# A change to a kernel

A Trainium2 kernel in raw Bass. Each change is traced through the code before it is run; then its result is given, and at the end why.

## The inputs

From the reference program:

~~~python
D_MODEL = 4096
BATCH = 1
SEQ = 256
DEPTH = 1
DEC_BATCH = 1
DEC_SEQ = 32
PAST_LEN = 128
CHUNK = 64
N_META = 16
EPS = 1e-6
V_HEAD = 128
QK_NOPE = 128
QK_ROPE = 64
Q_LORA = 1536
KV_LORA = 512
MLA_HEADS = (D_MODEL // 2) // V_HEAD
MLA_WIDTH = MLA_HEADS * V_HEAD
ATTN_SCALE = (QK_NOPE + QK_ROPE) ** -0.5
ROPE_THETA = 10000.0
Q_BLOCK = 128
ML_DV = 512
ML_DQK = 256
ML_HEADS = (D_MODEL // 2) // ML_DV
ML_WIDTH = ML_HEADS * ML_DV
ML_BLOCK = 16
D_MIX = MLA_WIDTH + ML_WIDTH
OFF_CQ = 0
OFF_CKV = OFF_CQ + Q_LORA
OFF_KPE = OFF_CKV + KV_LORA
OFF_MQ = OFF_KPE + QK_ROPE
OFF_MK = OFF_MQ + ML_HEADS * ML_DQK
OFF_MV = OFF_MK + ML_HEADS * ML_DQK
OFF_MO = OFF_MV + ML_WIDTH
OFF_MI = OFF_MO + ML_WIDTH
OFF_MF = OFF_MI + ML_HEADS
OFF_ZA = OFF_MF + ML_HEADS
OFF_ZB = OFF_ZA + MLA_WIDTH
IN_COLS = OFF_ZB + ML_WIDTH
kernel_name = 'hymba_mla_mlstm_streaming_step'
_drawn_inputs = setup_inputs
def setup_inputs(seed: int = 0) -> dict:
    key = jax.random.key(seed)
    ks = jax.random.split(key, 24)
    nrm = lambda k, shape, s=1.0: s * jax.random.normal(k, shape, jnp.float32)
    gain = lambda k, shape: 1.0 + 0.02 * jax.random.normal(k, shape, jnp.float32)
    return {
        'x_prompt': nrm(ks[0], (BATCH, SEQ, D_MODEL)),
        'x_sample': nrm(ks[1], (DEC_BATCH, DEC_SEQ, D_MODEL)),
        'cache_ckv': nrm(ks[2], (DEC_BATCH, PAST_LEN, KV_LORA)),
        'cache_kpe': nrm(ks[3], (DEC_BATCH, PAST_LEN, QK_ROPE)),
        'state_C': nrm(ks[4], (DEC_BATCH, ML_HEADS, ML_DQK, ML_DV), 0.1),
        'state_n': nrm(ks[5], (DEC_BATCH, ML_HEADS, ML_DQK), 0.5),
        'state_m': nrm(ks[6], (DEC_BATCH, ML_HEADS)),
        'meta_tokens': nrm(ks[7], (N_META, D_MODEL)),
        'norm_gain': gain(ks[8], (D_MODEL,)),
        'w_in': nrm(ks[9], (D_MODEL, IN_COLS), D_MODEL ** -0.5),
        'b_igate': nrm(ks[10], (ML_HEADS,), 0.1),
        'b_fgate': 3.0 + nrm(ks[11], (ML_HEADS,), 0.1),
        'q_a_norm': gain(ks[12], (Q_LORA,)),
        'w_q_up': nrm(ks[13], (Q_LORA, MLA_HEADS * (QK_NOPE + QK_ROPE)), Q_LORA ** -0.5),
        'q_nope_norm': gain(ks[14], (QK_NOPE,)),
        'q_rope_norm': gain(ks[15], (QK_ROPE,)),
        'kv_a_norm': gain(ks[16], (KV_LORA,)),
        'k_rope_norm': gain(ks[17], (QK_ROPE,)),
        'w_kv_up': nrm(ks[18], (KV_LORA, MLA_HEADS * (QK_NOPE + V_HEAD)), KV_LORA ** -0.5),
        'k_nope_norm': gain(ks[19], (QK_NOPE,)),
        'ml_out_norm': gain(ks[20], (ML_HEADS, ML_DV)),
        'w_out': nrm(ks[21], (D_MIX, D_MODEL), D_MIX ** -0.5),
    }
def setup_inputs(seed=0):
    import zlib
    import numpy as np
    out = dict(_drawn_inputs(seed))
    spreads = {}
    factors = {'q_a_norm': 8.0,
     'q_nope_norm': 8.0,
     'q_rope_norm': 8.0,
     'kv_a_norm': 2.787,
     'k_rope_norm': 2.83,
     'k_nope_norm': 8.0,
     'ml_out_norm': 8.0}
    for name, (base, spread) in spreads.items():
        noise = np.random.default_rng([zlib.crc32(name.encode()), seed]).standard_normal(out[name].shape)
        drawn = base * np.exp(spread * noise) if base else spread * noise
        out[name] = __import__('jax').numpy.asarray(drawn.astype(out[name].dtype))
    for name, factor in factors.items():
        out[name] = (out[name] * factor).astype(out[name].dtype)
    return out
~~~

## The kernel

This version passes the check below. Parts that the changes do not touch are left out, as marked.

~~~python
from contextlib import ExitStack
import concourse.bass as bass
import numpy as np
from concourse import mybir
D_MODEL = 4096
SEQ, DEC, PAST, N_META = 256, 32, 128, 16
KV_LORA, Q_LORA, ROPE = 512, 1536, 64
MLA_HEADS, NOPE, V_HEAD = 16, 128, 128
ML_HEADS, DQK, DV = 4, 256, 512
OFF_CQ = 0
OFF_CKV = OFF_CQ + Q_LORA
OFF_KPE = OFF_CKV + KV_LORA
# ... lines 13 to 19 left out
EPS = 1e-6
# ... lines 21 to 23 left out
P = 128
NT = N_META + SEQ + DEC
NQ = SEQ + DEC
NKV = NT + PAST
C_SAMPLE = N_META + SEQ
KT = D_MODEL // P
KQ = Q_LORA // P
KC = KV_LORA // P
TOK = [(0, 128), (128, 128), (256, 48)]
TAIL = C_SAMPLE - 256
X_TOK = [(0, 112), (112, 96), (208, 96)]
WIDE = 72
NKX = NKV + N_META
PROB = [(0, N_META + P), (256, C_SAMPLE), (560, NKX - 256)]
# ... lines 38 to 40 left out
MLW = [(0, 288), (288, 176), (464, 48)]
# ... lines 42 to 50 stand in the diff
NAR_UNITS = 8
U_PAIR = U_NAR + NAR_UNITS
PAIR_UNITS = KQ + KC
U_ML = U_PAIR + (MLA_HEADS // 2) * PAIR_UNITS
# ... lines 55 to 63 stand in the diff
    ("bulk0", 1, (2, 2, 2, 1, 1, 1, 1, 1)),
# ... lines 65 to 83 left out
BASE = bank_base()
# ... lines 85 to 91 stand in the diff
_n = 0
for _name, _w in CONST_PARTS:
# ... lines 94 to 99 stand in the diff
    t = np.zeros((P, CONST_COLS), np.float32)
    def part(name):
# ... lines 102 to 107 stand in the diff
            part("rot")[64 * b + 32 + f, 64 * b + f] = -1.0
            part("rot")[64 * b + f, 64 * b + 32 + f] = 1.0
# ... lines 110 to 115 left out
    part("cos")[:] = np.tile(np.cos(ang), (4, 1))
    part("sin")[:] = np.tile(np.sin(ang), (4, 1))
# ... lines 118 to 121 left out
    for (c0, rows), (at, width) in zip(TOK, MLW):
# ... lines 123 to 126 left out
    barred = np.zeros((3, NQ + NKX), np.float32)
    for r, (q0, q1, k0) in enumerate(((0, CHUNK, N_META + CHUNK), (P, P + CHUNK, N_META + P + CHUNK), (SEQ, NQ, 256))):
# ... lines 129 to 137 stand in the diff
    ds = bass.ds
    ctx = ExitStack()
    with ctx:
        def keep(stack):
            return lambda name, shape, dt=f32: stack.enter_context(nc.sbuf_tensor(name, shape, dt))
        def sem(name):
            return ctx.enter_context(nc.semaphore(name))
        sb = keep(ctx)
        raw = sb("raw", [P, RAW_SLOTS, 1024])
        whi = sb("whi", [P, HL_SLOTS, 512], f32r)
        wlo = sb("wlo", [P, HL_SLOTS, 512], f32r)
# ... lines 149 to 154 stand in the diff
        def c(name, rows=P):
            a, w = CONST_AT[name]
            return con[0:rows, a:a + w]
        ident, blockones, ones, rot, dup = c("ident"), c("blockones"), c("ones"), c("rot"), c("dup", 72)
        cosT, sinT = c("cos"), c("sin")
        px = ExitStack()
# ... lines 161 to 171 stand in the diff
        cqhi = sb2("cqhi", [P, KQ, NQ], f32r)
# ... lines 173 to 183 left out
        rsb = sb2("rsb", [P, 3 * NQ])
        rope1 = sb2("rope1", [P, NT])
        rope2 = sb2("rope2", [P, NT])
# ... lines 187 to 195 left out
        ckvf = sb2("ckvf", [P, KC, NT])
# ... lines 197 to 200 left out
        rs3 = rsb[:, :].rearrange("p (t n) -> p t n", t=3)
# ... lines 202 to 204 left out
        orow = vt[:, :, :].rearrange("p a b -> p (a b)")
# ... lines 206 to 211 stand in the diff
        mask = sb3("mask", [P, 512])
        kws = sb3("kws", [P, 4, DQK])
        vtok = sb3("vtok", [P, 3, DV])
        E = sb3("E", [P, 512])
# ... lines 216 to 222 stand in the diff
        emcol = sb3("emcol", [P, 3, ML_HEADS])
        wi = sb3("wi", [P, DEC])
# ... lines 225 to 232 left out
        dsb = sb3("dsb", [P, 3])
        dinv = sb3("dinv", [P, 3])
# ... lines 235 to 240 stand in the diff
        mkT = mkT_[:, 0:2 * NT].rearrange("p (d n) -> p d n", d=2)
        mvT = keep(pm)("mvT", [P, 4, NT])
        pm.close()
        sg = sb3("sg", [P, 4, NQ])
        gt = sb3("gt", [P, 4, NQ])
# ... lines 246 to 258 left out
        bank = [ctx.enter_context(nc.psum_tensor(f"bank{b}", [P, 512], f32)) for b in range(8)]
        full = [sem(f"bank{b}_full") for b in range(8)]
        free = [sem(f"bank{b}_free") for b in range(8)]
        raw_in = [sem(f"raw{s}_in") for s in range(RAW_SLOTS)]
# ... lines 263 to 272 stand in the diff
            "ckv_squares", "ckv_summed", "ckv_rstd", "ckv_normed", "ckv_hi", "ckv_lo"))
        cache_in = sem("cache_in")
        kp_sq, kp_rs, kp_c, kp_a, kp_n = (sem(n) for n in (
            "kpe_squares", "kpe_rstd", "kpe_cos", "kpe_added", "kpe_normed"))
        kp_st, rope_zero, qn_zero, barred_in, kp_rows, ck_out, ck_tail_out, kp_out = (sem(n) for n in (
# ... lines 278 to 288 left out
        nml_s, nml_d, wt_p, wt_d, wt_x, wt_m, wi_d, dec_d, kws_d = (sem(n) for n in (
            "nML_prompt", "nML_sample", "wtmp_prompt", "wtmp_sample", "wtmp_exp", "wtmp_masked", "wi_done",
            "decay_done", "kws_done"))
        qw_z, qw_d = sem("qw_zero"), sem("qw_done")
        C0_in, Cp_out, Cs_out = sem("C0_in"), sem("C_prompt_out"), sem("C_sample_out")
# ... lines 294 to 300 stand in the diff
        w_in_t = w_in.rearrange("(k p) c -> p k c", p=P)
# ... lines 302 to 307 left out
        def _(sp):
            def load(b, slot, dst, src):
                if not isinstance(b, int) or b >= RAW_SLOTS:
                    sp.wait_ge(lo_done, 2 * b - 2 * RAW_SLOTS + 2)
                sp.dma_start(dst, src).then_inc(raw_in[slot], 16)
            def group(b0, col, src=w_in_t, blocks=KT // 2, width=512, first=0):
                for n in range(first, blocks):
# ... lines 315 to 323 stand in the diff
            for n in range(NAR_UNITS // 2):
                b = U_NAR // 2 + n
                dst = raw[:, n % RAW_SLOTS, 0:8 * 72].rearrange("p (k c) -> p k c", k=8)
                load(b, n % RAW_SLOTS, dst[:, :, 0:ROPE], w_in_t[:, 8 * n:8 * n + 8, OFF_KPE:OFF_KPE + ROPE])
                load(b, n % RAW_SLOTS, dst[:, :, ROPE:72], w_in_t[:, 8 * n:8 * n + 8, OFF_MI:OFF_MI + 8])
            def pair(b0, n):
                for m in range(KQ // 2):
                    s = m % RAW_SLOTS
                    dst = raw[:, s, 0:768].rearrange("p (k c) -> p k c", k=2)
# ... lines 333 to 367 left out
        def landed(before, local, extra=0, dmas=1):
# ... lines 369 to 372 left out
        def parts(local, width):
            src, hi, lo = raw_unit(local, width), whi[:, local % HL_SLOTS, 0:width], wlo[:, local % HL_SLOTS, 0:width]
# ... lines 375 to 379 left out
        def steps(n, now, after, hooks=lambda k: None):
            for k in range(n):
                if k + AHEAD < n:
                    now(k + AHEAD)
                elif after is not None:
                    after(k + AHEAD - n)
# ... lines 386 to 399 stand in the diff
                if not (isinstance(u, int) and u < HL_SLOTS):
                    act.wait_ge(unit_used, u - HL_SLOTS + 2)
# ... lines 402 to 437 stand in the diff
                nc.scalar.activation(xhi[:, k, :], bank[b][:, 0:NT], ACT.Copy,
                                     scale=G[:, G_X + k:G_X + k + 1]).then_inc(xhi_d, 1)
            def cq_evict(i):
                for ct in (0, 2):
                    act.wait_ge(full[ct], use("cq", ct, 0, i) + 1)
                    nc.scalar.copy(cqraw[:, ds(i * 4 + ct, 1), :], bank[ct][:, 0:NQ]).then_inc(free[ct], 1)
            for k in range(4):
                x_tile(k)
                if k == 1:
# ... lines 447 to 461 stand in the diff
                    act.wait_ge(cq_n, t + 1)
                    nc.scalar.copy(cqhi[:, t, :], cqraw[:, t, :]).then_inc(cq_hi, 1)
            def narrow_units(k):
                unit(U_NAR + k, k, landed(T_NAR, k, 0, 2), 288)
            def pair_units(n):
                def split(k):
# ... lines 468 to 476 stand in the diff
                act.wait_ge(free[bank_no], used + 1)
                nc.scalar.activation(dst, dst, ACT.Exp, scale=-0.5).then_inc(done, 1)
# ... lines 479 to 560 left out
            for j in range(0, 6):
                steps(PAIR_UNITS, pair_units(j + 1), pair_units(j + 2), attention("step", j, j))
                v_evict("step", j, j + 1)
# ... lines 564 to 581 stand in the diff
                    act.wait_ge(ml_zero, 1)
                    R = rows
                    nc.scalar.activation(R["mrow"][:, 0:NT], R["xf"][:, 0:NT], ACT.Abs).then_inc(r_abs, 1)
                    act.wait_ge(r_abs, 1)
                    nc.scalar.activation(R["mrow"][:, 0:NT], R["mrow"][:, 0:NT], ACT.Exp, scale=-1.0).then_inc(r_e, 1)
                    act.wait_ge(r_e, 1)
                    nc.scalar.activation(R["mrow"][:, 0:NT], R["mrow"][:, 0:NT], ACT.Ln, bias=1.0).then_inc(r_l, 1)
                if k == 12:
                    act.wait_ge(r_v, 11)
                    act.wait_ge(full[7], use("rows", 7) + 1)
                    for t, (_, n) in enumerate(MQT):
# ... lines 593 to 599 stand in the diff
                        act.wait_ge(full[4], use(phase, 4, 0, i) + 1)
                        nc.scalar.copy(Mb[:, :], bank[4][:, 0:NT + 1]).then_inc(free[4], 1)
                        act.wait_ge(free[4], use(phase, 4, 0, i) + 1)
                        act.wait_ge(nml_d, h + 1)
                        nc.scalar.activation(wi[:, :], Mb[:, C_SAMPLE:NT], ACT.Exp, scale=-1.0,
                                             bias=Mb[:, NT:NT + 1]).then_inc(wi_d, 1)
                        nc.scalar.activation(decay[:, :], Mb[:, NT:NT + 1], ACT.Exp,
                                             bias=nML[:, 1:2]).then_inc(dec_d, 1)
# ... lines 608 to 641 left out
            for h in range(0, 3):
# ... lines 643 to 659 stand in the diff
            gate("gate0", 0, 0)
# ... lines 661 to 665 left out
            def mix(t):
                src = attnT[:, t, :] if t < 16 else hT[:, t - 16, :]
# ... lines 668 to 696 left out
# ... lines 697 to 718 stand in the diff
                b = 4 + k % 4
                dve.wait_ge(xhi_d, k + 1)
                stt(xlo[:, k, :], bank[b][:, 0:NT], G[:, G_X + k:G_X + k + 1], xhi[:, k, :].bitcast(f32),
                    ALU.mult, ALU.subtract).then_inc(free[b], 1)
            def cq_evict(i):
                for ct in (1, 3):
                    dve.wait_ge(full[ct], use("cq", ct, 0, i) + 1)
                    nc.vector.tensor_copy(cqraw[:, ds(i * 4 + ct, 1), :], bank[ct][:, 0:NQ]).then_inc(free[ct], 1)
            for k in range(4):
                x_tile(k)
                if k < AHEAD:
# ... lines 730 to 738 stand in the diff
            ts_(rotq[:, :], rot, gsc[:, 1:2], None, ALU.mult).then_inc(gsc_d, 1)
# ... lines 740 to 749 stand in the diff
# ... lines 750 to 755 left out
# ... lines 756 to 764 stand in the diff
                    for t in range(KC):
                        stt(ckvf[:, t, :], ckvf[:, t, :], G[:, G_KVA + t:G_KVA + t + 1], rs2[:, 0, 0:NT],
                            ALU.mult, ALU.mult).then_inc(ck_n, 1)
                if k == 6:
# ... lines 769 to 774 left out
# ... lines 775 to 781 stand in the diff
                        dve.wait_ge(ck_hi, t + 2)
                        tt(cklo[:, t, 0:NT], ckvf[:, t, :], ckhi[:, t, 0:NT].bitcast(f32),
# ... lines 784 to 880 left out
            steps(PAIR_UNITS, pair_units(7), big_units(U_ML), attention("step", 6, 6))
# ... lines 882 to 897 stand in the diff
                return nc.vector.tensor_tensor_scan(dst[:, a:b], data[:, a:b], other[:, a:b], init, op[0], op[1])
# ... lines 899 to 921 left out
                    nc.vector.tensor_copy(R["Mrow"][:, NT:NT + 1], gate_b[:, 2:3]).then_inc(r_v, 1)
# ... lines 923 to 1018 left out
            for h in range(0, 3):
                qk = big_units(U_ML + 2 * KT + h * (2 * KT))
                v = big_units(U_ML + 3 * KT + h * (2 * KT))
                steps(KT, qk, v, mlstm("ml", h, h))
                qk_evict("ml", h, h + 1)
                steps(KT, v, big_units(U_ML + 4 * KT + h * (2 * KT)))
                mv_evict("ml", 1, h, h + 1)
# ... lines 1026 to 1033 stand in the diff
                odd, even, after = (big_units(U_GATE + n * KT + g * (2 * KT)) for n in (1, 2, 3))
                steps(KT, odd, even)
# ... lines 1036 to 1038 left out
            def mix(t):
                dve.wait_ge(mix_hi, t + 1)
                src = attnT[:, t, :] if t < 16 else hT[:, t - 16, :]
# ... lines 1042 to 1079 left out
        def _(pe):
            mm, tr = nc.tensor.matmul, nc.tensor.transpose
# ... lines 1082 to 1089 left out
            def fill(phase, b, nth=0, i=0):
# ... lines 1091 to 1106 stand in the diff
                n = NT - c0
                for k in range(KT):
                    pe.wait_ge(lo_done, u + k + 1)
                    if ready is not None:
                        pe.wait_ge(ready, k + 1)
                    if x_ready:
                        pe.wait_ge(free[4 + k % 4], use("x", 4 + k % 4, k // 4) + 1)
                    for ct in range(4):
                        if k == 0:
                            fill(phase, b0 + ct, nth, i)
                        s = slice(ct * P, ct * P + P)
                        skip = N_META if ct < queries else 0
                        mc = slice(0, NQ) if a_hi is mhi else slice(c0 + skip, NT)
                        ins = mm3(bank[b0 + ct][:, skip:n], whi[:, k % HL_SLOTS, s], wlo[:, k % HL_SLOTS, s],
                                  a_hi[:, k, mc], a_lo[:, k, mc], k == 0, k == KT - 1, k == 0 and ct == 0)
                        if k == KT - 1:
                            ins.then_inc(full[b0 + ct], 1)
                    if k < KT - 1:
                        ins.then_inc(unit_used, 1)
                    hooks(k)
# ... lines 1127 to 1134 stand in the diff
                    if t == 0:
# ... lines 1136 to 1487 left out
        def _(pool):
# ... lines 1489 to 1508 stand in the diff
            for b in range(4, 8):
                pool.wait_ge(full[b], use("cq", b))
# ... lines 1511 to 1516 stand in the diff
            pool.wait_ge(rope_zero, 4)
            for h, r in ((0, 64), (1, 0)):
                pool.dma_start(qpm[h][r:r + 3, 0:NQ], barred[:, 0:NQ]).then_inc(barred_in, 16)
                pool.dma_start(kpe2[h][r:r + 3, :], barred[:, NQ:NQ + NKX]).then_inc(barred_in, 16)
# ... lines 1521 to 1614 left out
            with pool.Fori(0, 3) as h:
                mlstm("ml", h, h)
# ... lines 1617 to 1642 stand in the diff
                pool.dma_start(xres[:, 1, :], x_prompt[0, 128:256, cs]).then_inc(xres_in, 16)
                pool.dma_start(xres[0:DEC, 2, :], x_sample[0, :, cs]).then_inc(xres_in, 16)
# ... lines 1645 to 1669 left out
def kernel(**inputs):
    import concourse.bacc as bacc
    from concourse.bass_utils import run_bass_kernel_spmd
    nc = bacc.Bacc("TRN2", target_bir_lowering=False, num_devices=1)
# ... lines 1674 to 1680 stand in the diff
# ... lines 1681 to 1686 left out
~~~

## The check

Each version is built for the chip and then run in the instruction-level simulator with its race detector on. The run must end, and the outputs must be finite and agree with the reference within bounds. A version can fail by a data race, a semaphore race, a deadlock, NaN or inf, wrong values, a read of memory that it has not written, or a refusal by the build. The simulator fills memory that was never written with NaN and refuses most reads of bytes that still belong to an earlier tile.

## Change 1, to the kernel above

~~~diff
--- before.py
+++ after.py
@@ -42,9 +42,9 @@
 RAW_SLOTS = 4
 HL_SLOTS = 4
 AHEAD = HL_SLOTS - 1
-X_ORDER = (2, 0, 1)
-XH = (slice(0, D_MODEL // 2), slice(D_MODEL // 2, D_MODEL))
-X_PARTS = 4
+X_BLOCKS = [(0, 512), (512, 1024), (1024, 2048), (2048, 3072), (3072, 4096)]
+X_PIECES = (4, 2, 4, 2, 2)
+SQ_PARTS = 4
 U_CQ = 0
 U_CKV = U_CQ + 3 * KT
 U_NAR = U_CKV + KT
@@ -55,9 +55,9 @@
 U_GATE = U_ML + ML_HEADS * 2 * KT
 U_OUT = U_GATE + 12 * KT
 PHASES = [
-    ("gain", 1, (0, 0, 0, 0, 1, 0, 0, 0)),
     ("x", 1, (0, 0, 0, 0, 8, 8, 8, 8)),
     ("cq", 3, (1, 1, 1, 1, 0, 0, 0, 0)),
+    ("rms", 1, (0, 0, 0, 0, 1, 0, 0, 0)),
     ("ckv", 1, (1, 1, 1, 1, 1, 0, 0, 0)),
     ("narrow", 1, (1, 0, 0, 0, 0, 0, 0, 0)),
     ("latent", 1, (0, 0, 0, 0, 2, 2, 3, 3)),
@@ -85,7 +85,7 @@
 def use(phase, bank, nth=0, i=0):
     before, uses = BASE[phase]
     return before[bank] + nth + i * uses[bank]
-CONST_PARTS = [("ident", 128), ("blockones", 128), ("ones", 128), ("rot", 128), ("dup", 128),
+CONST_PARTS = [("ident", 128), ("perm", 112), ("blockones", 128), ("ones", 128), ("rot", 128), ("dup", 128),
                ("cos", NT), ("sin", NT),
                ("rowmask", 4)]
 CONST_AT = {}
@@ -94,6 +94,7 @@
     CONST_AT[_name] = (_n, _w)
     _n += _w
 CONST_COLS = _n
+CONST_FIRST = 128 + 112
 G_X, G_QA, G_KVA, G_MLO, G_QN, G_KN, G_QR, G_KR, G_N0 = 0, 32, 44, 48, 64, 65, 66, 67, 68
 G_ROWS = 76
 def shape_constants():
@@ -102,6 +103,7 @@
         a, w = CONST_AT[name]
         return t[:, a:a + w]
     part("ident")[:] = np.eye(P, dtype=np.float32)
+    part("perm")[0:112, :] = np.roll(np.eye(112, dtype=np.float32), N_META, axis=1)
     for b in range(2):
         part("blockones")[64 * b:64 * b + 64, 64 * b:64 * b + 64] = 1.0
         for f in range(32):
@@ -129,9 +131,18 @@
         barred[r, q0:q1] = 1.0
         barred[r, NQ + k0:NQ + k0 + (CHUNK if r < 2 else TAIL)] = NEG
     return t, mask, barred
+def gain_columns(inputs):
+    t = np.zeros((P, G_ROWS), np.float32)
+    for at, name in ((G_X, "norm_gain"), (G_QA, "q_a_norm"), (G_KVA, "kv_a_norm"), (G_MLO, "ml_out_norm"),
+                     (G_QN, "q_nope_norm"), (G_KN, "k_nope_norm"), (G_N0, "state_n")):
+        rows = np.asarray(inputs[name]).reshape(-1, P)
+        t[:, at:at + len(rows)] = rows.T
+    for at, name in ((G_QR, "q_rope_norm"), (G_KR, "k_rope_norm")):
+        t[0:64, at] = t[64:P, at] = np.asarray(inputs[name])
+    return t
 def hymba_step(nc, x_prompt, x_sample, cache_ckv, cache_kpe, state_C, state_n, state_m, meta, norm_gain,
                w_in, b_ig, b_fg, q_a, w_qu, q_nope, q_rope, kv_a, k_rope, w_kvu, k_nope, ml_out, w_out,
-               consts, mlmask, barred,
+               consts, mlmask, barred, gains,
                y_p, y_s, ckv_p, kpe_p, C_p, n_p, m_p, ckv_s, kpe_s, C_s, n_s, m_s):
     f32, f32r = mybir.dt.float32, mybir.dt.float32r
     ALU, ACT, AX = mybir.AluOpType, mybir.ActivationFunctionType, mybir.AxisListType
@@ -149,6 +160,9 @@
         con = sb("con", [P, CONST_COLS])
         G = sb("G", [P, G_ROWS])
         nraw = sb("nraw", [72, NT])
+        rB = sb("rB", [P, NT])
+        xss = sb("xss", [P, 3 * SQ_PARTS])
+        ssq = sb("ssq", [P, 3])
         epsc = sb("epsc", [P, 1])
         gate_b = sb("gate_b", [ML_HEADS, 3])
         attnT = sb("attnT", [P, MLA_HEADS, NQ])
@@ -161,11 +175,7 @@
         xhi = keep(px)("xhi", [P, KT, NT], f32r)
         xlo = keep(px)("xlo", [P, KT, NT], f32r)
         p1 = ExitStack()
-        xt = [keep(p1)(f"xt{t}", [P, D_MODEL]) for t in range(3)]
-        Grows = keep(p1)("Grows", [G_ROWS, P])
-        xss = keep(p1)("xss", [P, 4])
-        xbias = keep(p1)("xbias", [P, 1])
-        xrs = keep(p1)("xrs", [P, 3])
+        xt = keep(p1)("xt", [P, 3, D_MODEL])
         p1.close()
         p2 = ExitStack()
         sb2 = keep(p2)
@@ -206,6 +216,8 @@
         cacher = orow[:, 0:640]
         kout = rope2[:, 0:192]
         sqk0 = sq2[:, 0, 0:NT]
+        diag, vB, eB = rope1, rope2, rsb[:, NQ:NQ + NT]
+        junk = ckvf[:, :, :].rearrange("p a b -> p (a b)")[:, 0:D_MODEL // SQ_PARTS]
         p3 = ExitStack()
         sb3 = keep(p3)
         hT = sb3("hT", [P, 16, NQ])
@@ -216,7 +228,7 @@
         Pt = sb3("Pt", [P, 464 + WIDE])
         Mb = sb3("Mb", [P, NT + 1])
         Mh = sb3("Mh", [P, NT + 1])
-        rows = {n: sb3(n, [ML_HEADS, NT + 1]) for n in ("ig", "xf", "lf", "bsum", "Mrow")}
+        rows = {n: sb3(n, [ML_HEADS, NT + 1]) for n in ("bsum", "Mrow")}
         rows_ = {n: sb3(n, [P, NT + 1]) for n in ("crow", "mrow")}
         rows.update({n: rows_[n][0:ML_HEADS, :] for n in rows_})
         ccol = sb3("ccol", [P, 3, ML_HEADS])
@@ -235,6 +247,7 @@
         hss = sb3("hss", [P, 3])
         hfac = sb3("hfac", [P, 3])
         hn = sb3("hn", [P, 3, DV])
+        rows.update({n: hn[0:ML_HEADS, t, 0:NT + 1] for t, n in enumerate(("ig", "xf", "lf"))})
         pm = ExitStack()
         mqT = keep(pm)("mqT", [P, 2, NT])
         mkT_ = keep(pm)("mkT", [P, NT + 256 + WIDE])
@@ -263,10 +276,11 @@
         hi_done = sem("hi_done")
         lo_done = sem("lo_done")
         unit_used = sem("unit_used")
-        const_in, grows_in, eps_set = sem("const_in"), sem("grows_in"), sem("eps_set")
-        xrow_in = [sem(f"xrow{t}_in") for t in (0, "1_left", 2, "1_right")]
-        xbias_d = sem("x_bias_done")
-        xsq, xln, xrstd, xscaled, xhi_d = (sem(n) for n in ("x_squares", "x_ln", "x_rstd", "x_scaled", "x_hi"))
+        const_in, ident_in, gains_in, eps_set = sem("const_in"), sem("ident_in"), sem("gains_in"), sem("eps_set")
+        x_in = [sem(f"x_block{b}_in") for b in range(len(X_BLOCKS))]
+        xsq, ssq_d, diag_d, rln, rB_d, eB_d, xhi_d = (sem(n) for n in (
+            "x_squares", "x_square_sums", "diag_done", "r_ln", "rB_done", "eB_done", "x_hi"))
+        cq_var = sem("cq_var")
         cq_sq, cq_ssm, cq_rs, cq_n, cq_hi, cq_lo = (sem(n) for n in (
             "cq_squares", "cq_summed", "cq_rstd", "cq_normed", "cq_hi", "cq_lo"))
         ck_sq, ck_ssm, ck_rs, ck_n, ck_hi, ck_lo = (sem(n) for n in (
@@ -294,7 +308,7 @@
         den_d, dab_d, dmx_d, din_d = (sem(n) for n in ("den_copied", "den_abs", "den_max", "den_inv"))
         hsq_d, hln_d, hrs_d, hf_d = (sem(n) for n in ("h_squares", "h_ln", "h_rstd", "h_factor"))
         n_d, n_out = sem("n_prompt_done"), sem("n_out")
-        sg_d, gm_d = sem("sigmoid_done"), sem("gate_applied")
+        sg_d, gt_d, gm_d = sem("sigmoid_done"), sem("silu_done"), sem("gate_applied")
         mix_hi, mix_lo = sem("mix_hi"), sem("mix_lo")
         xres_in, y_out = sem("xres_in"), sem("y_out")
         passed_pe, passed_pool = sem("passed_pe"), sem("passed_pool")
@@ -315,9 +329,28 @@
                     s = n % RAW_SLOTS
                     dst = raw[:, s, 0:2 * width].rearrange("p (k c) -> p k c", k=2)
                     load(b0 + n, s, dst, src[:, 2 * n:2 * n + 2, ds(col, width)])
-            for t in (1, 3):
-                sp.wait_ge(xrow_in[t], 16)
-            group(0, OFF_CQ)
+            def x_rest(b):
+                a, z = X_BLOCKS[b]
+                sp.dma_start(xt[0:64, 2, a:z], x_prompt[0, 192:256, a:z]).then_inc(x_in[b], 16)
+            def x_ends(b, a, z):
+                sp.dma_start(xt[64:96, 2, a:z], x_sample[0, :, a:z]).then_inc(x_in[b], 16)
+                sp.dma_start(xt[96:112, 0, a:z], meta[:, a:z]).then_inc(x_in[b], 16)
+            def first_weights(n):
+                load(n, n, raw[:, n, :].rearrange("p (k c) -> p k c", k=2),
+                     w_in_t[:, 2 * n:2 * n + 2, OFF_CQ:OFF_CQ + 512])
+            sp.dma_start(G[:, :], gains).then_inc(gains_in, 16)
+            x_rest(0)
+            x_ends(0, 0, 1024)
+            first_weights(0)
+            x_rest(1)
+            first_weights(1)
+            x_ends(2, 1024, D_MODEL)
+            x_rest(2)
+            first_weights(2)
+            first_weights(3)
+            x_rest(3)
+            x_rest(4)
+            group(0, OFF_CQ, first=RAW_SLOTS)
             with sp.Fori(1, 3) as i:
                 group(i * (KT // 2), OFF_CQ + i * 512)
             group(U_CKV // 2, OFF_CKV)
@@ -386,14 +419,11 @@
                 hooks(k)
         @block.scalar
         def _(act):
+            act.dma_start(con[:, 0:CONST_FIRST], consts[:, 0:CONST_FIRST]).then_inc(ident_in, 16)
             nc.scalar.preload_act_table_set("natural_log_exp_and_others")
-            act.dma_start(xt[2][0:64, :], x_prompt[0, 192:256, :]).then_inc(xrow_in[2], 16)
-            act.dma_start(xt[2][64:96, :], x_sample[0, :, :]).then_inc(xrow_in[2], 16)
-            act.dma_start(xt[0][0:N_META, :], meta).then_inc(xrow_in[0], 16)
-            act.dma_start(xt[0][N_META:112, :], x_prompt[0, 0:96, :]).then_inc(xrow_in[0], 16)
-            for half, t in enumerate((1, 3)):
-                act.dma_start(xt[1][0:96, XH[half]], x_prompt[0, 96:192, XH[half]]).then_inc(xrow_in[t], 16)
-            junk = attnT[:, :, :].rearrange("p a b -> p (a b)")
+            for b, (a, z) in enumerate(X_BLOCKS):
+                act.dma_start(xt[0:96, 0:2, a:z], x_prompt[0, 0:192, a:z].rearrange("(t p) c -> p t c", p=96))\
+                    .then_inc(x_in[b], 16)
             def unit(u, local, t, width=512):
                 if local % 2 == 0:
                     act.wait_ge(raw_in[(local // 2) % RAW_SLOTS], t)
@@ -402,36 +432,11 @@
                 for src, hi, _ in parts(local, width):
                     ins = nc.scalar.copy(hi, src)
                 ins.then_inc(hi_done, 1)
-            act.wait_ge(eps_set, 1)
-            for done, t in enumerate(X_ORDER):
-                n = X_TOK[t][1]
-                if t == 1:
-                    act.wait_ge(xrow_in[1], 16)
-                    act.wait_ge(xsq, 2)
-                    nc.scalar.activation(junk[0:n, 0:D_MODEL // 2], xt[1][0:n, XH[0]], ACT.Square,
-                                         accum_out=xss[0:n, 3:4]).then_inc(xsq, 1)
-                    act.wait_ge(xrow_in[3], 16)
-                    act.wait_ge(xsq, 3)
-                    nc.scalar.activation(junk[0:n, 0:D_MODEL // 2], xt[1][0:n, XH[1]], ACT.Square,
-                                         accum_out=xss[0:n, 1:2]).then_inc(xsq, 1)
-                    act.wait_ge(xsq, 4)
-                    act.wait_ge(xbias_d, 1)
-                else:
-                    act.wait_ge(xrow_in[t], 32)
-                    if done:
-                        act.wait_ge(xsq, done)
-                    nc.scalar.activation(junk[0:n, 0:D_MODEL], xt[t][0:n, :], ACT.Square,
-                                         accum_out=xss[0:n, t:t + 1]).then_inc(xsq, 1)
-                    act.wait_ge(xsq, done + 1)
-                nc.scalar.activation(xrs[0:n, t:t + 1], xss[0:n, t:t + 1], ACT.Ln, scale=1.0 / D_MODEL,
-                                     bias=(xbias if t == 1 else epsc)[0:n, :]).then_inc(xln, 1)
-                act.wait_ge(xln, done + 1)
-                nc.scalar.activation(xrs[0:n, t:t + 1], xrs[0:n, t:t + 1], ACT.Exp, scale=-0.5).then_inc(xrstd, 1)
             def cq_units(i):
                 return lambda k: unit(i * KT + k, k, landed(T_CQ, k, i * turns))
             for k in range(AHEAD - 1):
                 cq_units(0)(k)
-            act.wait_ge(free[4], use("gain", 4) + 1)
+            act.wait_ge(gains_in, 16)
             def x_tile(k):
                 b = 4 + k % 4
                 act.wait_ge(full[b], use("x", b, k // 4) + 1)
@@ -447,15 +452,34 @@
                     cq_units(0)(AHEAD - 1)
             steps(KT, cq_units(0), cq_units(1), lambda k: x_tile(k + 4) if k + 4 < KT else None)
             cq_evict(0)
-            for i in range(1, 3):
-                steps(KT, cq_units(i), cq_units(i + 1))
-                cq_evict(i)
+            def x_squares(k):
+                if k % 2 == 0 and k < 2 * 3 * SQ_PARTS:
+                    done, (t, q) = k // 2, divmod(k // 2, SQ_PARTS)
+                    n, w = X_TOK[t][1], D_MODEL // SQ_PARTS
+                    for b in range(len(X_BLOCKS)):
+                        if done == 0:
+                            act.wait_ge(x_in[b], 16 * X_PIECES[b])
+                    if done == 0:
+                        act.wait_ge(eps_set, 2)
+                    else:
+                        act.wait_ge(xsq, done)
+                    nc.scalar.activation(junk[0:n, :], xt[0:n, t, q * w:q * w + w], ACT.Square,
+                                         accum_out=xss[0:n, SQ_PARTS * t + q:SQ_PARTS * t + q + 1]).then_inc(xsq, 1)
+            def row_rstd(k):
+                if k == 12:
+                    act.wait_ge(free[4], use("rms", 4) + 1)
+                    nc.scalar.activation(rB[:, :], vB[:, :], ACT.Ln).then_inc(rln, 1)
+                    act.wait_ge(rln, 1)
+                    nc.scalar.activation(rB[:, :], rB[:, :], ACT.Exp, scale=-0.5).then_inc(rB_d, 1)
+            steps(KT, cq_units(1), cq_units(2), x_squares)
+            cq_evict(1)
+            steps(KT, cq_units(2), cq_units(3), row_rstd)
+            cq_evict(2)
             def ckv_hooks(k):
                 if k == 16:
-                    act.wait_ge(full[4], use("ckv", 4) + 1)
-                    nc.scalar.activation(rs3[:, 0, :], bank[4][:, 0:NQ], ACT.Ln, scale=1.0 / Q_LORA,
-                                         bias=epsc[:, :]).then_inc(free[4], 1)
-                    act.wait_ge(free[4], use("ckv", 4) + 1)
+                    act.wait_ge(cq_var, 1)
+                    nc.scalar.activation(rs3[:, 0, :], rs3[:, 0, :], ACT.Ln).then_inc(cq_rs, 1)
+                    act.wait_ge(cq_rs, 1)
                     nc.scalar.activation(rs3[:, 0, :], rs3[:, 0, :], ACT.Exp, scale=-0.5).then_inc(cq_rs, 1)
                 if 18 <= k < 18 + KQ:
                     t = k - 18
@@ -468,9 +492,6 @@
                     unit(U_PAIR + n * PAIR_UNITS + k, k, landed(T_PAIR, k, n * pair_turns), 384 if k < KQ else 512)
                 return split
             steps(KT, lambda k: unit(U_CKV + k, k, landed(T_CKV, k)), narrow_units, ckv_hooks)
-            for ct in (0, 2):
-                act.wait_ge(full[ct], use("ckv", ct) + 1)
-                nc.scalar.copy(ckvf[:, ct, :], bank[ct][:, 0:NT]).then_inc(free[ct], 1)
             def rstd(dst, src, scale, bank_no, used, done):
                 act.wait_ge(full[bank_no], used + 1)
                 nc.scalar.activation(dst, src, ACT.Ln, scale=scale, bias=epsc[:, :]).then_inc(free[bank_no], 1)
@@ -564,18 +585,6 @@
             steps(PAIR_UNITS, pair_units(7), big_units(U_ML, T_ML, 0, 2), attention("step", 6, 6))
             v_evict("step", 6, 7)
             steps(KT, big_units(U_ML, T_ML, 0, 2), big_units(U_ML + KT, T_ML, 2 * turns), attention("ml0qk", 0, 7))
-            def qk_evict(phase, i, h):
-                for ct in (0, 2):
-                    act.wait_ge(full[ct], use(phase, ct, 0, i) + 1)
-                    if ct == 0:
-                        nc.scalar.copy(mqT[:, 0, N_META:NT], bank[0][:, N_META:NT]).then_inc(free[0], 1)
-                    else:
-                        nc.scalar.mul(mkT[:, 0, :], bank[2][:, 0:NT], DQK ** -0.5).then_inc(free[2], 1)
-            def mv_evict(phase, nth, i, h):
-                for ct in (0, 2):
-                    act.wait_ge(full[ct], use(phase, ct, nth, i) + 1)
-                    nc.scalar.copy(mvT[:, ct, :], bank[ct][:, 0:NT]).then_inc(free[ct], 1)
-            qk_evict("ml0qk", 0, 0)
             def row_hooks(k):
                 if k == 4:
                     act.wait_ge(free[5], use("rows", 5) + 1)
@@ -593,7 +602,6 @@
                         nc.scalar.activation(emcol[0:n, t, :], bank[7][0:n, 4 * t:4 * t + 4], ACT.Exp,
                                              scale=-1.0).then_inc(free[7] if t == 2 else r_em, 1)
             steps(KT, big_units(U_ML + KT, T_ML, 2 * turns), big_units(U_ML + 2 * KT, T_ML, 3 * turns, 2), row_hooks)
-            mv_evict("ml0v", 0, 0, 0)
             def mlstm(phase, i, h):
                 def hooks(k):
                     if k == 3:
@@ -643,17 +651,12 @@
                 qk = big_units(U_ML + 2 * KT + h * (2 * KT), T_ML, (h + 1) * (3 * turns), 2)
                 v = big_units(U_ML + 3 * KT + h * (2 * KT), T_ML, (h + 1) * (3 * turns) + 2 * turns)
                 steps(KT, qk, v, mlstm("ml", h, h))
-                qk_evict("ml", h, h + 1)
                 steps(KT, v, big_units(U_ML + 4 * KT + h * (2 * KT), T_ML, (h + 2) * (3 * turns), 2))
-                mv_evict("ml", 1, h, h + 1)
                 act.wait_ge(Cp_out, 16 * h + 16)
             def gate(phase, i, g, b0=0):
                 for ct in range(4):
-                    act.wait_ge(full[b0 + ct], use(phase, b0 + ct, 0, i) + 1)
-                    if not (isinstance(g, int) and g == 0):
-                        act.wait_ge(gm_d, 4 * g - 3 + ct)
-                    ins = nc.scalar.activation(sg[:, ct, :], bank[b0 + ct][:, 0:NQ], ACT.Sigmoid)
-                    ins.then_inc(sg_d, 1)
+                    act.wait_ge(free[b0 + ct], use(phase, b0 + ct, 0, i) + 1)
+                    nc.scalar.activation(sg[:, ct, :], gt[:, ct, :], ACT.Sigmoid).then_inc(sg_d, 1)
             def gate_units(g):
                 return big_units(U_GATE + g * KT, T_GATE, g * turns)
             steps(KT, gate_units(0), gate_units(1), mlstm("gate0", 0, 3))
@@ -697,22 +700,12 @@
         def _(dve):
             tt, ts_, stt = nc.vector.tensor_tensor, nc.vector.tensor_scalar, nc.vector.scalar_tensor_tensor
             nc.vector.memset(epsc[:, :], EPS).then_inc(eps_set, 1)
+            nc.vector.memset(xss[:, :], 0.0).then_inc(eps_set, 1)
             def unit(u, local, width=512):
                 dve.wait_ge(hi_done, u + 1)
                 for src, hi, lo in parts(local, width):
                     ins = tt(lo, src, hi.bitcast(f32), ALU.subtract)
                 ins.then_inc(lo_done, 1)
-            for done, t in enumerate(X_ORDER):
-                n = X_TOK[t][1]
-                if done == 2:
-                    dve.wait_ge(full[4], use("gain", 4) + 1)
-                    nc.vector.tensor_copy(G[:, :], bank[4][:, 0:G_ROWS]).then_inc(free[4], 1)
-                    dve.wait_ge(xsq, 3)
-                    ts_(xbias[0:n, :], xss[0:n, 3:4], 1.0 / D_MODEL, EPS, ALU.mult, ALU.add).then_inc(xbias_d, 1)
-                dve.wait_ge(xrstd, done + 1)
-                for q in range(X_PARTS if done == 2 else 1):
-                    s = slice(q * D_MODEL // X_PARTS, (q + 1) * D_MODEL // X_PARTS) if done == 2 else slice(0, D_MODEL)
-                    ts_(xt[t][0:n, s], xt[t][0:n, s], xrs[0:n, t:t + 1], None, ALU.mult).then_inc(xscaled, 1)
             def cq_units(i):
                 return lambda k: unit(i * KT + k, k)
             def x_tile(k):
@@ -730,9 +723,27 @@
                     cq_units(0)(k)
             steps(KT, cq_units(0), cq_units(1), lambda k: x_tile(k + 4) if k + 4 < KT else None)
             cq_evict(0)
-            for i in range(1, 3):
-                steps(KT, cq_units(i), cq_units(i + 1))
-                cq_evict(i)
+            def row_squares(k):
+                if k == 0:
+                    dve.wait_ge(xsq, 3 * SQ_PARTS)
+                    dve.wait_ge(ident_in, 16)
+                    for t, (c0, n) in enumerate(X_TOK):
+                        nc.vector.tensor_reduce(ssq[0:n, t:t + 1], xss[0:n, SQ_PARTS * t:SQ_PARTS * t + SQ_PARTS],
+                                                AX.X, ALU.add).then_inc(ssq_d, 1)
+                    for t, (c0, n) in enumerate(X_TOK):
+                        dve.wait_ge(ssq_d, t + 1)
+                        ts_(diag[0:n, c0:c0 + n], c("ident" if t else "perm", n)[:, 0:n], ssq[0:n, t:t + 1], None,
+                            ALU.mult).then_inc(diag_d, 1)
+                if k == 10:
+                    dve.wait_ge(full[4], use("rms", 4) + 1)
+                    ts_(vB[:, :], bank[4][:, 0:NT], 1.0 / D_MODEL, EPS, ALU.mult, ALU.add).then_inc(free[4], 1)
+                    dve.wait_ge(free[4], use("rms", 4) + 1)
+                    ts_(eB, vB[:, :], EPS, None, ALU.mult).then_inc(eB_d, 1)
+            steps(KT, cq_units(1), cq_units(2))
+            cq_evict(1)
+            steps(KT, cq_units(2), cq_units(3), row_squares)
+            cq_evict(2)
+            dve.wait_ge(const_in, 16)
             ts_(gsc[:, 0:1], G[:, G_QN:G_QN + 1], ATTN_SCALE, None, ALU.mult).then_inc(gsc_d, 1)
             ts_(gsc[:, 1:2], G[:, G_QR:G_QR + 1], ATTN_SCALE, None, ALU.mult).then_inc(gsc_d, 1)
             dve.wait_ge(gsc_d, 2)
@@ -740,10 +751,15 @@
             nc.vector.memset(qn_[:, 2 * NQ:SEQ + NQ + WIDE], 0.0).then_inc(qn_zero, 1)
             ts_(rope1[:, 0:P], rot, G[:, G_KR:G_KR + 1], None, ALU.mult).then_inc(gsc_d, 1)
             def ckv_hooks(k):
+                if k == 16:
+                    dve.wait_ge(full[4], use("ckv", 4) + 1)
+                    dve.wait_ge(eB_d, 1)
+                    stt(rs3[:, 0, :], bank[4][:, 0:NQ], 1.0 / Q_LORA, eB[:, N_META:NT], ALU.mult, ALU.add)\
+                        .then_inc(cq_var, 1)
                 if 17 <= k < 17 + KQ + 1:
                     t = k - 17
                     if t == 0:
-                        dve.wait_ge(cq_rs, 1)
+                        dve.wait_ge(cq_rs, 2)
                     if t < KQ:
                         stt(cqraw[:, t, :], cqraw[:, t, :], G[:, G_QA + t:G_QA + t + 1], rs3[:, 0, :],
                             ALU.mult, ALU.mult).then_inc(cq_n, 1)
@@ -756,9 +772,10 @@
             def pair_units(n):
                 return lambda k: unit(U_PAIR + n * PAIR_UNITS + k, k, 384 if k < KQ else 512)
             steps(KT, lambda k: unit(U_CKV + k, k), narrow_units, ckv_hooks)
-            for ct in (1, 3):
+            dve.wait_ge(rB_d, 1)
+            for ct in range(4):
                 dve.wait_ge(full[ct], use("ckv", ct) + 1)
-                nc.vector.tensor_copy(ckvf[:, ct, :], bank[ct][:, 0:NT]).then_inc(free[ct], 1)
+                tt(ckvf[:, ct, :], bank[ct][:, 0:NT], rB[:, :], ALU.mult).then_inc(free[ct], 1)
             def latent_norm(k):
                 if k == 5:
                     dve.wait_ge(ck_rs, 1)
@@ -775,7 +792,7 @@
                     nc.vector.tensor_copy(kpe2[1][64:P, NT:NKV], bank[7][64:P, 0:PAST]).then_inc(free[7], 1)
             steps(NAR_UNITS, narrow_units, pair_units(0), latent_norm)
             dve.wait_ge(full[0], use("narrow", 0) + 1)
-            nc.vector.tensor_copy(nraw[:, :], bank[0][0:72, 0:NT]).then_inc(free[0], 1)
+            tt(nraw[:, :], bank[0][0:72, 0:NT], rB[0:72, :], ALU.mult).then_inc(free[0], 1)
             def latent(k):
                 if k == 0:
                     for t in range(KC):
@@ -882,16 +899,18 @@
             pair_end(6, 7)
             steps(KT, big_units(U_ML), big_units(U_ML + KT), attention("ml0qk", 0, 7))
             def qk_evict(phase, i, h):
-                for ct in (1, 3):
+                for ct in range(4):
                     dve.wait_ge(full[ct], use(phase, ct, 0, i) + 1)
-                    if ct == 1:
-                        nc.vector.tensor_copy(mqT[:, 1, N_META:NT], bank[1][:, N_META:NT]).then_inc(free[1], 1)
+                    if ct < 2:
+                        tt(mqT[:, ct, N_META:NT], bank[ct][:, N_META:NT], rB[:, N_META:NT], ALU.mult)\
+                            .then_inc(free[ct], 1)
                     else:
-                        ts_(mkT[:, 1, :], bank[3][:, 0:NT], DQK ** -0.5, None, ALU.mult).then_inc(free[3], 1)
+                        stt(mkT[:, ct - 2, :], bank[ct][:, 0:NT], DQK ** -0.5, rB[:, :], ALU.mult, ALU.mult)\
+                            .then_inc(free[ct], 1)
             def mv_evict(phase, nth, i, h):
-                for ct in (1, 3):
+                for ct in range(4):
                     dve.wait_ge(full[ct], use(phase, ct, nth, i) + 1)
-                    nc.vector.tensor_copy(mvT[:, ct, :], bank[ct][:, 0:NT]).then_inc(free[ct], 1)
+                    tt(mvT[:, ct, :], bank[ct][:, 0:NT], rB[:, :], ALU.mult).then_inc(free[ct], 1)
             qk_evict("ml0qk", 0, 0)
             R = rows
             def scan(dst, data, a, b, init, op, other):
@@ -1026,8 +1045,13 @@
                 dve.wait_ge(Cs_out, 16 * h + 16)
             def silu(phase, i, g, b0=0):
                 for ct in range(4):
+                    dve.wait_ge(full[b0 + ct], use(phase, b0 + ct, 0, i) + 1)
+                    if g:
+                        dve.wait_ge(gm_d, 4 * g - 3 + ct)
+                    tt(gt[:, ct, :], bank[b0 + ct][:, 0:NQ], rB[:, N_META:NT], ALU.mult).then_inc(free[b0 + ct], 1)
+                for ct in range(4):
                     dve.wait_ge(sg_d, 4 * g + ct + 1)
-                    tt(gt[:, ct, :], bank[b0 + ct][:, 0:NQ], sg[:, ct, :], ALU.mult).then_inc(free[b0 + ct], 1)
+                    tt(gt[:, ct, :], gt[:, ct, :], sg[:, ct, :], ALU.mult).then_inc(gt_d, 1)
             steps(KT, big_units(U_GATE), big_units(U_GATE + KT), mlstm("gate0", 0, 3))
             silu("gate0", 0, 0)
             for g in range(0, 5):
@@ -1091,16 +1115,16 @@
                 before = use(phase, b, nth, i)
                 if not (isinstance(before, int) and before == 0):
                     pe.wait_ge(free[b], before)
-            pe.wait_ge(const_in, 16)
-            pe.wait_ge(grows_in, 16 * 11)
-            tr(bank[4][:, 0:G_ROWS], Grows[:, :], ident[0:G_ROWS, 0:G_ROWS]).then_inc(full[4], 1)
+            pe.wait_ge(ident_in, 16)
             def x_tile(k):
                 b = 4 + k % 4
                 fill("x", b, k // 4)
                 for t, (c0, n) in enumerate(X_TOK):
-                    if t == 0 and k % (KT // X_PARTS) == 0:
-                        pe.wait_ge(xscaled, 3 + k // (KT // X_PARTS))
-                    ins = tr(bank[b][:, c0:c0 + n], xt[t][0:n, k * P:(k + 1) * P], ident[0:n, 0:n])
+                    for m, (a, _) in enumerate(X_BLOCKS):
+                        if t == 0 and k * P == a:
+                            pe.wait_ge(x_in[m], 16 * X_PIECES[m])
+                    ins = tr(bank[b][:, c0:c0 + n], xt[0:n, t, k * P:(k + 1) * P],
+                             c("ident" if t else "perm", n)[:, 0:n])
                 ins.then_inc(full[b], 1)
             def group(u, phase, nth, i, c0, hooks=lambda k: None, a_hi=xhi, a_lo=xlo, ready=None, x_ready=False,
                       queries=0, b0=0):
@@ -1127,8 +1151,16 @@
             for k in range(4):
                 x_tile(k)
             group(0, "cq", 0, 0, N_META, lambda k: x_tile(k + 4) if k + 4 < KT else None, x_ready=True)
-            for i in range(1, 3):
-                group(i * KT, "cq", 0, i, N_META)
+            def row_sums(k):
+                if k == 6:
+                    pe.wait_ge(const_in, 16)
+                    pe.wait_ge(diag_d, 3)
+                    fill("rms", 4)
+                    for t, (c0, n) in enumerate(X_TOK):
+                        ins = mm(bank[4][:, c0:c0 + n], ones[0:n, :], diag[0:n, c0:c0 + n], start=True, stop=True)
+                    ins.then_inc(full[4], 1)
+            group(KT, "cq", 0, 1, N_META)
+            group(2 * KT, "cq", 0, 2, N_META, row_sums)
             def cq_squares(k):
                 if 2 <= k < 2 + KQ:
                     t = k - 2
@@ -1489,20 +1521,8 @@
             tt, ts_ = nc.gpsimd.tensor_tensor, nc.gpsimd.tensor_scalar
             def apart():
                 pool.sem_inc(passed_pool, 1)
-            def rows_of(v, n):
-                return v.rearrange("(r c) -> r c", c=P) if n > 1 else v.rearrange("(a c) -> a c", a=1)
-            pool.dma_start(Grows[G_X:G_X + 32, :], rows_of(norm_gain, 32)).then_inc(grows_in, 16)
-            pool.dma_start(Grows[G_QA:G_QA + 12, :], rows_of(q_a, 12)).then_inc(grows_in, 16)
-            pool.dma_start(Grows[G_KVA:G_KVA + 4, :], rows_of(kv_a, 4)).then_inc(grows_in, 16)
-            pool.dma_start(Grows[G_MLO:G_MLO + 16, :], ml_out.rearrange("h (r c) -> (h r) c", c=P)).then_inc(grows_in, 16)
-            pool.dma_start(Grows[G_QN:G_QN + 1, :], rows_of(q_nope, 1)).then_inc(grows_in, 16)
-            pool.dma_start(Grows[G_KN:G_KN + 1, :], rows_of(k_nope, 1)).then_inc(grows_in, 16)
-            for half in range(2):
-                s = slice(64 * half, 64 * half + 64)
-                pool.dma_start(Grows[G_QR:G_QR + 1, s], rows_of(q_rope, 1)).then_inc(grows_in, 16)
-                pool.dma_start(Grows[G_KR:G_KR + 1, s], rows_of(k_rope, 1)).then_inc(grows_in, 16)
-            pool.dma_start(Grows[G_N0:G_N0 + 8, :], state_n[0].rearrange("h (r c) -> (h r) c", c=P)).then_inc(grows_in, 16)
-            pool.dma_start(con[:, :], consts).then_inc(const_in, 16)
+            pool.wait_ge(x_in[len(X_BLOCKS) - 1], 32)
+            pool.dma_start(con[:, CONST_FIRST:CONST_COLS], consts[:, CONST_FIRST:CONST_COLS]).then_inc(const_in, 16)
             pool.dma_start(gate_b[:, 0:1], b_ig.rearrange("(h a) -> h a", a=1)).then_inc(gb_in, 16)
             pool.dma_start(gate_b[:, 1:2], b_fg.rearrange("(h a) -> h a", a=1)).then_inc(gb_in, 16)
             pool.dma_start(gate_b[:, 2:3], state_m.rearrange("a h -> h a")).then_inc(gb_in, 16)
@@ -1511,6 +1531,7 @@
             pool.dma_start(cacher[:, 0:512], cache_ckv[0]).then_inc(cache_in, 16)
             pool.dma_start(cacher[:, 512:576], cache_kpe[0]).then_inc(cache_in, 16)
             pool.dma_start(cacher[:, 576:640], cache_kpe[0]).then_inc(cache_in, 16)
+            pool.wait_ge(xsq, 3 * SQ_PARTS)
             for h in range(2):
                 nc.gpsimd.memset(kpe2[h][:, :], 0.0).then_inc(rope_zero, 1)
                 nc.gpsimd.memset(qpm[h][:, :], 0.0).then_inc(rope_zero, 1)
@@ -1617,26 +1638,26 @@
                 pool.wait_ge(Cs_out, 16 * h + 16)
                 apart()
             mlstm("gate0", 0, 3)
-            def apply(phase, i, dst, at, src, b0=0):
+            def apply(done, dst, at, src):
                 for ct in range(4):
-                    pool.wait_ge(free[b0 + ct], use(phase, b0 + ct, 0, i) + 1)
+                    pool.wait_ge(gt_d, done + ct + 1)
                     tt(dst[:, ds(at + ct, 1), :], dst[:, ds(at + ct, 1), :], src[:, ct:ct + 1, :], ALU.mult)\
                         .then_inc(gm_d, 1)
-            apply("gate0", 0, attnT, 0, gt)
-            apply("gates", 0, attnT, 4, gt, 4)
-            apply("gates", 0, attnT, 8, gt)
-            apply("gates", 1, attnT, 12, gt, 4)
-            apply("gates", 1, hT, 0, sg)
-            apply("gates", 2, hT, 4, sg, 4)
-            apply("gates", 2, hT, 8, sg)
-            apply("gates", 3, hT, 12, sg, 4)
-            apply("gates", 3, hT, 0, gt)
-            apply("gates", 4, hT, 4, gt, 4)
-            apply("gates", 4, hT, 8, gt)
+            apply(4 * 0, attnT, 0, gt)
+            apply(4 * 1, attnT, 4, gt)
+            apply(4 * 2, attnT, 8, gt)
+            apply(4 * 3, attnT, 12, gt)
+            apply(4 * 4, hT, 0, sg)
+            apply(4 * 5, hT, 4, sg)
+            apply(4 * 6, hT, 8, sg)
+            apply(4 * 7, hT, 12, sg)
+            apply(4 * 8, hT, 0, gt)
+            apply(4 * 9, hT, 4, gt)
+            apply(4 * 10, hT, 8, gt)
             pool.wait_ge(free[0], use("nout", 0) + 1)
             pool.dma_start(n_p[0].rearrange("h (r c) -> (h r) c", c=P), nrow[0:8, :]).then_inc(n_out, 16)
             pool.dma_start(n_s[0].rearrange("h (r c) -> (h r) c", c=P), nrow[8:16, :]).then_inc(n_out, 16)
-            apply("gate11", 0, hT, 12, gt, 4)
+            apply(4 * 11, hT, 12, gt)
             def fetch_x(g):
                 cs = ds(g * 512, 512)
                 pool.dma_start(xres[:, 0, :], x_prompt[0, 0:128, cs]).then_inc(xres_in, 16)
@@ -1674,7 +1695,7 @@
     arrays, args = {}, []
     table, mask, barred = shape_constants()
     for name, a in [(n, inputs[n]) for n in _INS] + [("shape_table", table), ("mlstm_mask", mask),
-                                                 ("barred_keys", barred)]:
+                                                 ("barred_keys", barred), ("gain_columns", gain_columns(inputs))]:
         a = np.ascontiguousarray(a)
         arrays[f"in_{name}_dram"] = a
         args.append(nc.dram_tensor(f"in_{name}_dram", a.shape, mybir.dt.from_np(a.dtype),
~~~

### Trace

1. Diff inventory, in order.
 - Constants: `X_BLOCKS`, `X_PIECES` and `SQ_PARTS` replace `X_ORDER`, `XH` and `X_PARTS`. In `PHASES`, `gain` goes and `rms` (bank 4, one use) comes after `cq`.
 - `CONST_PARTS` gains `perm`; `CONST_FIRST` = 240; `gain_columns` is a host table loaded into `G`.
 - New SBUF: `rB`, `ssq`; `xss` moves out of p1 and widens to [P, 3 * SQ_PARTS]. `xt` becomes one [P,3,4096] tensor.
 - Aliases: `diag`=`rope1`, `vB`=`rope2`, `eB` in `rsb`, `junk` in `ckvf`; rows `ig`, `xf`, `lf` move into `hn`.
 - Semaphores: `ident_in`, `gains_in`, `x_in[5]`, `ssq_d`, `diag_d`, `rln`, `rB_d`, `eB_d`, `cq_var`, `gt_d`.
 - SP: x pieces interleaved with the first weight loads.
 - ACT: early rstd removed, `x_squares` and `row_rstd` added, cq rstd split, evictions removed.
 - DVE: `row_squares`, cq variance, evictions scaled by `rB`, two-stage `silu`.
 - PE: transposes against `perm`, and `row_sums` into bank 4.
 - Pool: gains loads removed, split constants, an `xsq` wait, `apply` on `gt_d`.
 - Host: one more argument.

2. Do the x pieces add up to the thresholds? ACT issues one DMA per block on `x_in[b]`, and SP one `x_rest(b)`. `x_ends(0, 0, 1024)` adds two on block 0 and covers columns of blocks 0 and 1; `x_ends(2, 1024, D_MODEL)` adds two on block 2 and covers blocks 2 to 4. Counts are 4, 2, 4, 2, 2, equal to `X_PIECES`. PE waits at k*128 = 0, 512, 1024, 2048, 3072, so k = 0, 4, 8, 16, 24, in order; the block 0 wait also covers the end rows of block 1. Each wait takes the full sum of its semaphore, which agrees with the Trainium skill's DMA page, where only the full count means that all data landed. Closed.

3. Is the row order right? Tile 0 holds prompt rows 0..95 at partitions 0..95 and meta at 96..111. `np.roll(eye(112), 16, axis=1)` puts row i's one at column (i+16)%112: row 0 goes to 16, row 95 to 111, row 96 to 0. `in.T @ perm` thus restores meta then prompt. `diag` multiplies the same matrix by per-row `ssq`, so the ones product gives sums in token order. Tiles 1 (112..207) and 2 (208..303) use `ident`. These columns match.

4. Are the algebra and the rstd chain sound? `vB` = mean square + EPS, `rB` = vB^-0.5. For cq the unscaled variance needs EPS/rB² = EPS*vB, which is `eB`. Then `rs3` = bank4/1536 + eB, and Ln and Exp(-0.5) follow. `cq_var` orders DVE to ACT, and `cq_rs` now rises twice, with DVE waiting for 2. `eB` occupies `rsb` columns 288..591, apart from `rs3[:,0]` at 0..287. The values agree.

5. Are the squares ordered? `done` runs 0..11 at k = 0, 2, ..., 22; the first waits `eps_set` >= 2, the others `xsq` >= done, which serialises the shared `junk`. DVE waits `xsq` >= 12 before the reductions. `ssq_d` 1..3 gates the three `diag` writes, PE waits `diag_d` >= 3 and `const_in`. `xt` lives in p1, closed before p2, so p2 tensors written early could overlap it; the tensors on the left-out lines, with their offsets, are not printed, so that point stays unsettled and is not counted. Pool adds `xsq` >= 12 before the `kpe2` and `qpm` memsets.

6. Now bank 4 by counts, as `free[4]` feeds both `fill` and the waits of the evictors. Uses before each phase from `PHASES`: x 0, cq 8, rms 8, ckv 9, narrow 10, latent 10.
 - x: DVE's `stt(xlo...)` increments `free[b]`; 32 tiles over four banks give 8.
 - rms: `ts_(vB[:, :], bank[4]...)...then_inc(free[4], 1)` gives 9. The waits `use("rms", 4) + 1` = 9 in DVE and ACT are met.
 - ckv: PE may fill, as 9 uses are freed; `full[4]` reaches 10, and DVE's `use("ckv", 4) + 1` = 10 is met.

7. Who frees bank 4 after the ckv read? The removed ACT code did: `nc.scalar.activation(rs3[:, 0, :], bank[4]... ACT.Ln ...).then_inc(free[4], 1)`, followed by a wait on `free[4]`. The new reader is `stt(rs3[:, 0, :], bank[4][:, 0:NQ], ...).then_inc(cq_var, 1)`. The new ACT Ln reads `rs3`, not the bank, and increments `cq_rs`. Neither touches `free[4]`, so it stays at 9 while the table counts 10.

8. Could a left-out line supply it? The left-out lines are common to both versions. Before, the total was gain 1 + x 8 + ckv 1 = 10, and ACT waited for exactly `use("ckv", 4) + 1` = 10 after its own increment. The diff moves gain's one increment to rms and drops ckv's one with no replacement. The printed `ckv_hooks`, `cq_var` and `cq_rs` lines hold no other release. The deficit of one is therefore relative to a balanced sequence.

9. Where does the deficit bite? `fill` does `pe.wait_ge(free[b], before)`. The next bank 4 phase in the table is latent, with two uses; its first fill asks for 10 against 9. Its PE body is left out, but the consumers' side also shows it: the `rstd` helper waits `free[bank_no]` >= used+1 just after its own increment, and the mlstm hook does `nc.scalar.copy(Mb...).then_inc(free[4], 1)` then `act.wait_ge(free[4], use(phase, 4, 0, i) + 1)`. With one increment missing, each such wait sees one less than required, and the next increment can only come from a later use, behind the blocked engine. PE stops, then ACT and DVE starve behind it.

10. The remaining places, briefly. `G` is awaited by ACT on `gains_in`, and DVE reads it only after `xhi_d`. In `silu`, a `gt` write for g waits `gm_d` >= 4g-3+ct, ACT's sigmoid waits that write's `free`, the product waits `sg_d`, and Pool waits `gt_d` at 4g+ct+1. A `sg` overwrite follows the `gm_d` wait through `free`, so the gates using `sg` as source are covered as well. All `rB` readers sit behind DVE's `rB_d` wait. No second fault appears here.

11. Weighing: the possible overlap under `xt` cannot be established from the printed lines. The lost `free[4]` increment holds on every schedule and is met around the latent phase, before any output is complete. The forecast is that the run stops there with engines waiting for ever.

Verdict before the run: it deadlocks (chance of passing: 4 in 100).

### Result

The version deadlocked.

~~~text
DeadlockException: Deadlock detected!
simulate(): machine quiescent with 46 timeline(s) still parked — deadlock:
  core 0 I-11408: parked on SemWait { wait: SyncWait { sync_type: semaphore, id: 112, ant_name: Some("bank4_free"), wait_mode: sem_ge_imm, wait_value: Some(10), wait_reg: None }, receive_overhead_ns: 29 }
  core 0 I-11
~~~

## Trying a fix

Step 7 found this fault: I-11408 is parked on bank4_free >= 10, while x and rms supply 9. The repair makes the ckv `stt` release `free[4]`, because it is now the bank's reader, and ACT waits on that count. `cq_var` is then unused and goes.

~~~diff
--- before.py
+++ after.py
@@ -281,5 +281,4 @@
         xsq, ssq_d, diag_d, rln, rB_d, eB_d, xhi_d = (sem(n) for n in (
             "x_squares", "x_square_sums", "diag_done", "r_ln", "rB_done", "eB_done", "x_hi"))
-        cq_var = sem("cq_var")
         cq_sq, cq_ssm, cq_rs, cq_n, cq_hi, cq_lo = (sem(n) for n in (
             "cq_squares", "cq_summed", "cq_rstd", "cq_normed", "cq_hi", "cq_lo"))
@@ -478,5 +477,5 @@
             def ckv_hooks(k):
                 if k == 16:
-                    act.wait_ge(cq_var, 1)
+                    act.wait_ge(free[4], use("ckv", 4) + 1)
                     nc.scalar.activation(rs3[:, 0, :], rs3[:, 0, :], ACT.Ln).then_inc(cq_rs, 1)
                     act.wait_ge(cq_rs, 1)
@@ -756,5 +755,5 @@
                     dve.wait_ge(eB_d, 1)
                     stt(rs3[:, 0, :], bank[4][:, 0:NQ], 1.0 / Q_LORA, eB[:, N_META:NT], ALU.mult, ALU.add)\
-                        .then_inc(cq_var, 1)
+                        .then_inc(free[4], 1)
                 if 17 <= k < 17 + KQ + 1:
                     t = k - 17
~~~

The `stt` raises `free[4]` from 9 to 10 when its read of bank 4 and its write of `rs3` are complete. That satisfies the ACT Ln and the latent fill, and later counts of bank 4 match the table again. No later increment can reach 10 early, since the next fill waits for 10. The remaining risk is a hidden second fault, chiefly p2 tensors over `xt` while `x_squares` still reads it, or a wrong count in the gates. Chance of passing: 85 in 100.

The patched version passed the check.

The pass bears out the count: with the `stt` releasing `free[4]`, the latent phase gets its 10. The race detector reported nothing about memory under `xt`; that holds for the simulator and says nothing of a chip, where the patched version was not run. The patch cures the fault and gives up none of the change. `.then_inc(free[4], 1)` on ACT's `Ln` in place of its `cq_rs` increment, kept behind `cq_var`, would also close the count, if ACT then waited on `free[4]` before its `Exp` and DVE waited for `cq_rs` at 1 (not run). The forecast's "latent fill" rests on left-out PE code.

## Why change 1 failed

Each use of a PSUM bank must add one to `free[b]`, because `fill` waits for the number of earlier uses in `PHASES`. Before the change, ACT's `Ln` was both the reader and the releaser of the ckv use. The change made DVE's `stt` the reader, with `cq_var` as its increment, and left no releaser. A chip would be harmed: the wait can never be met, and the Trainium skill's page on hangs lists unsatisfiable semaphore waits as a cause (not run).

The trace in hindsight. Steps 6 and 7 decided it and hold. One false step: step 10 says "All `rB` readers sit behind DVE's `rB_d` wait", but ACT's in-place `Exp` reads `rB` behind `act.wait_ge(rln, 1)`, before `rB_d` rises; that read is ordered. Steps 8 and 9 leaned on left-out lines, the first for the absence of another release, the second for PE's latent body; the message and the pass agree with both, though the message names no engine. Step 5's doubt about memory under `xt` is not settled by the deadlock. The patched version keeps that layout and passes the simulator's check, which says nothing of a chip. No second fault showed.

To carry over. When a change moves or replaces the read of a PSUM bank, or swaps the semaphore that the read increments, check that some instruction still increments that bank's `free` count for that phase, since a later `fill` counts on it.
